# A change to a kernel

A Trainium2 kernel in raw Bass. Each change is traced through the code before it is run; then its result is given, and at the end why.

## The inputs

From the reference program:

~~~python
D_MODEL = 1024
BATCH = 1
SEQ = 512
DEPTH = 1
CTX_LEN = 256
GRID_W = 64
N_MOD = 6
ADA_SCALE = 0.5
LN_EPS = 1e-5
DN_ALPHA = (2 * DEPTH) ** 0.25
DN_BETA = (8 * DEPTH) ** -0.25
SSD_HEADS = 8
SSD_HEAD_DIM = 64
SSD_INNER = SSD_HEADS * SSD_HEAD_DIM
SSD_GROUPS = 2
SSD_STATE = 128
SSD_CONV = 3
SSD_CHUNK = 128
SSD_XBC = SSD_INNER + 2 * SSD_GROUPS * SSD_STATE
RWKV_HEADS = 4
RWKV_HEAD_DIM = 64
RWKV_WIDTH = RWKV_HEADS * RWKV_HEAD_DIM
RWKV_DECAY_LORA = 64
RWKV_ICLR_LORA = 64
RWKV_GATE_LORA = 128
RWKV_COLS = 3 * RWKV_WIDTH + 2 * RWKV_DECAY_LORA + 2 * RWKV_ICLR_LORA + RWKV_GATE_LORA
RWKV_LNX_EPS = 64e-5
GLA_HEADS = 4
GLA_KEY_DIM = 32
GLA_VAL_DIM = 64
GLA_K_WIDTH = GLA_HEADS * GLA_KEY_DIM
GLA_V_WIDTH = GLA_HEADS * GLA_VAL_DIM
GLA_GATE_LORA = 16
GLA_GATE_NORMALIZER = 16.0
GLA_CHUNK = 16
MIX_WIDTH = SSD_INNER + RWKV_WIDTH + GLA_V_WIDTH
N_EXPERTS = 64
TOP_K = 8
N_GROUPS = 8
TOPK_GROUPS = 4
EXPERT_DIM = 256
SHARED_DIM = 256
ROUTED_SCALE = 2.5
def setup_inputs(seed=0):
    out = dict(first_inputs(seed))
    for name, value in second_inputs(seed + 1).items():
        if name != "x":
            out[name + "_2"] = value
    return out
def setup_inputs(seed=0):
    import zlib
    import numpy as np
    out = dict(_drawn_inputs(seed))
    spreads = {}
    factors = {'ssd_conv_b': 3.512,
     'ssd_d': 3.195,
     'rwkv_w2': 3.695,
     'rwkv_a0': 6.4,
     'rwkv_kk': 2.67,
     'rwkv_lnx_w': 3.084,
     'rwkv_lnx_b': 4.662,
     'gla_norm_w': 2.88,
     'g_subln_2': 3.53,
     'g_ffn_2': 2.874,
     'g_final_2': 2.796}
    for name, (base, spread) in spreads.items():
        noise = np.random.default_rng([zlib.crc32(name.encode()), seed]).standard_normal(out[name].shape)
        drawn = base * np.exp(spread * noise) if base else spread * noise
        out[name] = jnp.asarray(drawn.astype(out[name].dtype))
    for name, factor in factors.items():
        out[name] = (out[name] * factor).astype(out[name].dtype)
    return out
~~~

## The kernel

This version passes the check below. Parts that the changes do not touch are left out, as marked.

~~~python
import numpy as np
import concourse.bass as bass
from concourse import mybir
from contextlib import ExitStack
F32 = mybir.dt.float32
I32 = mybir.dt.int32
ALU = mybir.AluOpType
ACT = mybir.ActivationFunctionType
AX = mybir.AxisListType
D = 1024
NIN = 3504
E05 = float(np.exp(-0.5))
ALPHA = float(2 ** 0.25)
def _const_mats():
    i = np.arange(128)
    s, t = i[:, None], i[None, :]
    m = {}
    for d in range(2):
        le = (s <= t) if d == 0 else (s >= t)
        lt = (s < t) if d == 0 else (s > t)
        gt = (s > t) if d == 0 else (s < t)
        b64 = s // 64 == t // 64
# ... lines 23 to 41 left out
    m["bd"] = s // 32 == np.arange(256)[None, :] // 64
    m["sw64"] = (s // 64 == t // 64) & ((s % 64 + 32) % 64 == t % 64)
    m["sw32"] = (s // 32 == t // 32) & ((s % 32 + 16) % 32 == t % 32)
    r0 = np.zeros((128, 128))
    r0[0] = 1
    m["row0"] = r0
    out, at, parts = {}, 0, []
# ... lines 49 to 54 left out
def _rope_tables():
    out = []
    for dim in (64, 32):
        half = dim // 2
        inv = 10000.0 ** (-np.arange(0, dim, 2, dtype=np.float32) / np.float32(dim))
        ang = np.arange(512, dtype=np.float32)[:, None] * inv.astype(np.float32)[None, :]
        c, s = np.cos(ang).T, np.sin(ang).T
        p = np.arange(128) % dim
        out.append(c[p % half])
        out.append(np.where((p < half)[:, None], -s[p % half], s[p % half]))
    return np.ascontiguousarray(np.stack(out, 1).astype(np.float32))
COLS = [("conv_w", 24), ("conv_b", 8), ("mu", 36), ("a0", 4), ("kk", 2), ("ka", 2), ("rk", 2),
        ("lnw", 2), ("lnb", 2), ("c", 8), ("cc", 8), ("g_mix", 16), ("g_ffn", 16), ("g_sub", 2),
        ("gla_w", 2), ("ssd_w", 4)]
ROWS = [("dtb", 16), ("alog", 16), ("ssd_d", 8), ("w0", 512), ("gb", 256), ("ln1w", 1024), ("ln1b", 1024),
        ("ln2w", 1024), ("ln2b", 1024), ("rb", 64), ("gfin", 1024), ("lam", 512)]
def _offsets(items):
    o, at = {}, 0
    for n, w in items:
        o[n] = (at, w)
        at += w
    return o, at
CO, CN = _offsets(COLS)
RO, RN = _offsets(ROWS)
class Queues:
    def __init__(self, nc, ctx):
        self.nc, self.ctx = nc, ctx
        self.q = {e: [] for e in ("pe", "act", "dve", "pool", "sp")}
        self.sem = {e: ctx.enter_context(nc.semaphore("s_" + e)) for e in ("pe", "act", "dve", "pool")}
        self.n = {e: 0 for e in self.sem}
        self.seen = {e: {} for e in self.q}
        self.dsem = [ctx.enter_context(nc.semaphore(f"s_dma{i}")) for i in range(48)]
        self.dn = [0] * 48
        self.dnext = 0
    def wait(self, e, *toks):
        for t in toks:
            if t is None:
                continue
            if isinstance(t, list):
                self.wait(e, *t)
                continue
            name, s, v = t
            if self.seen[e].get(name, 0) >= v:
                continue
            self.seen[e][name] = v
            self.q[e].append(lambda eng, s=s, v=v: eng.wait_ge(s, v))
    def op(self, e, fn, *toks, chain=None):
        self.wait(e, *toks)
        if (e != "pe" if chain is None else chain) and self.n[e]:
            self.wait(e, (e, self.sem[e], self.n[e]))
        self.n[e] += 1
        s = self.sem[e]
        self.q[e].append(lambda eng: fn(eng).then_inc(s, 1))
        return (e, s, self.n[e])
    def last(self, e):
        return (e, self.sem[e], self.n[e]) if self.n[e] else None
    def all(self):
        return [self.last(e) for e in self.sem]
    def dma(self, e, fn, *toks):
        i = self.dnext
        self.dnext = (i + 1) % 48
        s = self.dsem[i]
        if self.dn[i]:
            self.wait(e, (f"d{i}", s, self.dn[i]))
        self.wait(e, *toks)
        self.dn[i] += 16
        self.q[e].append(lambda eng: fn(eng).then_inc(s, 16))
        return (f"d{i}", s, self.dn[i])
    def barrier(self, engines=("pe", "act", "dve", "pool")):
        toks = self.all()
        for e in engines:
            self.wait(e, *toks)
    def emit(self):
        block = self.ctx.enter_context(self.nc.Block())
        for e, deco in (("sp", block.sync), ("act", block.scalar), ("dve", block.vector),
                        ("pool", block.gpsimd), ("pe", block.tensor)):
            lst = self.q[e]
            def body(eng, lst=lst):
                for f in lst:
                    f(eng)
            deco(body)
def run(*gens):
    gens = list(gens)
    while gens:
        for g in list(gens):
            try:
                next(g)
            except StopIteration:
                gens.remove(g)
class Ring:
    def __init__(self, K, buf, size):
        self.K, self.buf, self.size, self.pos, self.live = K, buf, size, 0, []
    def take(self, n):
        if self.pos + n > self.size:
            self.pos = 0
        a, b = self.pos, self.pos + n
        self.pos = b
        over = [x for x in self.live if x[0] < b and a < x[1]]
        self.live = [x for x in self.live if not (x[0] < b and a < x[1])]
        ent = [a, b, None]
        self.live.append(ent)
        for x in over:
            assert x[2] is not None, "ring slot still in use"
        return ent, self.buf[:, a:b], [x[2] for x in over]
    def load(self, srcs, n):
        ent, ap, over = self.take(n)
        toks = []
        for o, w, a, src in srcs:
            dst = ap[:, o:o + w]
            if a:
                dst = dst.rearrange("p (a b) -> p a b", a=a)
            toks.append(self.K.dma("sp", lambda e, dst=dst, src=src: e.dma_start(dst, src), over))
        return ent, ap, toks
def build(nc, A, out, DBG=None):
    ctx = ExitStack()
    with ctx:
        _program(nc, ctx, A, out, DBG)
def _program(nc, ctx, A, out, DBG):
    K = Queues(nc, ctx)
    op = K.op
    cmap, _ = _const_mats()
    def sb(name, shape, dt=F32, c=ctx):
        return c.enter_context(nc.sbuf_tensor(name, shape, dt))
    banks = [ctx.enter_context(nc.psum_tensor(f"ps{i}", [128, 512], F32)) for i in range(8)]
    free = [(b, None) for b in banks]
    def bank():
        b, tok = free.pop(0)
        K.wait("pe", tok)
        return b
    def give(b, *toks):
        free.append((b, list(toks)))
    def mm(o, l, r, *toks, start=True, stop=True, after=False):
        return op("pe", lambda e: e.matmul(o, l, r, start=start, stop=stop), *toks, chain=after)
    def tr(o, i, idn, *toks):
        return op("pe", lambda e: e.transpose(o, i, idn), *toks)
    def tt(o, a, b, alu, *toks, e="dve"):
        return op(e, lambda g: g.tensor_tensor(o, a, b, alu), *toks)
    def ts(o, a, s1, s2, o1, o2, *toks, e="dve"):
        if s2 is None:
            return op(e, lambda g: g.tensor_scalar(o, a, s1, None, o1), *toks)
        return op(e, lambda g: g.tensor_scalar(o, a, s1, s2, o1, o2), *toks)
    def stt(o, a, s, b, o1, o2, *toks):
        return op("dve", lambda g: g.scalar_tensor_tensor(out=o, in0=a, scalar=s, in1=b, op0=o1, op1=o2), *toks)
    def act(o, i, f, *toks, bias=None, scale=1.0, accum=None):
        kw = {"scale": scale}
        if bias is not None:
            kw["bias"] = bias
        if accum is not None:
            kw["accum_out"] = accum
        return op("act", lambda g: g.activation(o, i, f, **kw), *toks)
    def copy(o, i, *toks, e="dve"):
        if e == "act":
            return act(o, i, ACT.Copy, *toks)
        return op(e, lambda g: g.tensor_copy(o, i), *toks)
    def memset(o, v, *toks, e="pool"):
        return op(e, lambda g: g.memset(o, v), *toks)
    def recip(o, i, *toks):
        return op("dve", lambda g: g.reciprocal(o, i), *toks)
    def max8(o, i, *toks):
        return op("dve", lambda g: g.max(o, i), *toks)
    def strike(o, m, i, *toks):
        return op("dve", lambda g: g.match_replace(out=o, in_to_replace=m, in_values=i, imm_value=-3e38), *toks)
    def red(o, i, alu, *toks):
        return op("dve", lambda g: g.tensor_reduce(o, i, AX.X, alu), *toks)
    def dump(name, ap, *toks):
        if DBG is None or name not in DBG:
            return
        K.wait("sp", K.all())
        t = K.dma("sp", lambda e: e.dma_start(DBG[name], ap))
        for e in ("pe", "act", "dve", "pool"):
            K.wait(e, t)
    def bc(ap, n):
        return ap.unsqueeze(2).to_broadcast([ap.shape[0], ap.shape[1], n])
    def bcm(ap, n):
        return ap.unsqueeze(1).to_broadcast([ap.shape[0], n, ap.shape[1]])
    csb = sb("csb", [128, A["cst"].shape[1]])
    col = sb("col", [128, CN])
    xt = sb("xt", [128, 4, D])
    RS = 12288
    ringbuf = sb("ring", [128, RS])
    ring = Ring(K, ringbuf, RS)
# ... lines 236 to 238 left out
    def C(name):
        a, w = cmap[name]
        return csb[:, a:a + w]
    def cc(name, j=0, n=1):
        a = CO[name][0] + j
        return col[:, a:a + n]
    ident = C("ident")
    def rowload(dst, name, *toks, e="sp", j=0, n=None):
        a, w = RO[name]
        n = n or w
        src = A["rows"][:, a + j:a + j + n].partition_broadcast(128) if False else A["rows"][0:1, a + j:a + j + n].to_broadcast([128, n])
        return K.dma(e, lambda g: g.dma_start(dst, src), *toks)
    for e in ("pe", "dve", "act", "pool"):
        K.wait(e, t_cst, t_col)
    eps5 = sb("eps5", [128, 4])
    t_eps = memset(eps5[:, 0:1], 1e-5)
    memset(eps5[:, 1:2], 64e-5)
    memset(eps5[:, 2:3], 1e-6)
    t_eps = memset(eps5[:, 3:4], 1.0)
    K.wait("act", t_eps)
    EPS5, EPS64, EPS6, ONE = (eps5[:, j:j + 1] for j in range(4))
    stt6 = sb("stt6", [128, 2, 6])
    mv = sb("mv", [128, 2])
    rstd = sb("rstd", [128, 2])
    def ln_stats(src, *toks):
        for j in range(2):
            op("dve", lambda g, j=j: g.bn_stats(stt6[:, j, :], src[:, j * 512:(j + 1) * 512]), *toks)
        t = op("dve", lambda g: g.bn_aggr(mv[:, :], stt6[:, :, :]))
        t = act(rstd[:, 1:2], mv[:, 1:2], ACT.Sqrt, t, bias=EPS5)
        return recip(rstd[:, 0:1], rstd[:, 1:2], t)
    uT = sb("uT", [128, 8, 768])
    ym = uT[:, :, :].rearrange("p k t -> p (k t)")[:, 0:4096].rearrange("p (k t) -> p k t", k=8)
    modc = sb("modc", [128, 4, 8, 2])
    scv = sb("scv", [128, 8, 2])
    sig = sb("sigc", [128, 16])
    act(sig[:, 0:16], cc("c", 0, 16), ACT.Sigmoid)
    t = tt(sig[:, 0:16], sig[:, 0:16], cc("c", 0, 16), ALU.mult, K.last("act"))
    t_sc = copy(scv[:, :, :], sig[:, 0:16].rearrange("p (b k) -> p k b", b=2))
    def ada(sec, mrow, brow, g12=None):
        tb = K.dma("sp", lambda e: e.dma_start(brow[0:1, :], A["ada_b"][0:1, sec * D:(sec + 1) * D]), K.last("pe"))
        for h in range(2):
            w = sec * D + h * 512
            ent, wap, tk = ring.load([(0, 4096, 8, A["ada_w"][:, w:w + 512].rearrange("(k p) n -> p k n", p=128))], 4096)
            wv = wap.rearrange("p (k n) -> p k n", k=8)
            b = bank()
            mm(b[0:2, :], C("ones")[0:1, 0:2], brow[0:1, h * 512:(h + 1) * 512], tb, tk, t_sc, start=True, stop=False)
            for k in range(8):
                t = mm(b[0:2, :], scv[:, k, :], wv[:, k, :], start=False, stop=(k == 7))
            ent[2] = t
            t = act(mrow[0:2, h * 512:(h + 1) * 512], b[0:2, :], ACT.Copy, t, K.last("pe"))
            give(b, t)
            yield
        slot = {0: 0, 1: 1, 3: 2, 4: 3}.get(sec)
        if slot is not None:
            b = bank()
            for k in range(8):
                t = tr(b[:, 2 * k:2 * k + 2], mrow[0:2, k * 128:(k + 1) * 128], ident[0:2, 0:2], t)
            yield
            t = ts(modc[:, slot, :, :].rearrange("p k b -> p (k b)"), b[:, 0:16], 1.0 if slot in (1, 3) else 0.0, None, ALU.add, None, t)
            give(b, t)
        else:
            for h in range(2):
                b = bank()
                t = mm(b[:, :], C("row0")[0:2, :], mrow[0:2, h * 512:(h + 1) * 512], t)
                t2 = act(g12[:, 0 if sec == 2 else 1, h * 512:(h + 1) * 512], b[:, :], ACT.Copy, t)
                give(b, t2)
        yield
    with ExitStack() as s0:
# ... lines 307 to 324 left out
    xn = sb("xn", [128, 2, D], c=uctx)
    t_ctx = K.dma("sp", lambda e: e.dma_start(ctxt[:, :, :], A["ctx"].rearrange("(b p) d -> p b d", p=128)), K.all())
    t_mod = K.last("dve")
    xnt = [None, None]
    for b6 in range(6):
        src = ctxt[:, b6, :] if b6 < 2 else xt[:, b6 - 2, :]
        ln_stats(src, t_x, t_ctx)
        ts(xn[:, b6 % 2, :], src, mv[:, 0:1], rstd[:, 0:1], ALU.subtract, ALU.mult, xnt[b6 % 2])
        tn = K.last("dve")
        s = 1 if b6 < 2 else 0
        for hf in range(2):
# ... lines 336 to 354 left out
    def wload(c0, n):
        ent, wap, tk = ring.load([(0, 8 * n, 8, A["w_in"][:, c0:c0 + n].rearrange("(k p) n -> p k n", p=128))], 8 * n)
        return ent, wap.rearrange("p (k n) -> p k n", k=8), tk
    def proj_tok(wv, lo, n, b6, tk):
        b = bank()
        for k in range(8):
            t = mm(b[:, 0:n], uT[:, k, b6 * 128:(b6 + 1) * 128], wv[:, k, lo:lo + n], t_u, tk, start=(k == 0), stop=(k == 7))
        return b, t
    def proj_ch(wv, lo, n, tk, ctxtoo=True):
        b = bank()
        for k in range(8):
            t = mm(b[0:n, :], wv[:, k, lo:lo + n], uT[:, k, 256:768], t_u, tk, start=(k == 0), stop=(k == 7))
        b2 = None
        if ctxtoo:
            b2 = bank()
            for k in range(8):
                t = mm(b2[0:n, 0:256], wv[:, k, lo:lo + n], uT[:, k, 0:256], start=(k == 0), stop=(k == 7))
        return b, b2, t
    ent, wv, tk = wload(1536, 16)
# ... lines 374 to 377 left out
    ent[2] = K.last("pe")
# ... lines 379 to 381 left out
    act(sp1, sp1, ACT.Exp, scale=-1.0)
    t = act(sp1, sp1, ACT.Ln, bias=ONE)
    t_dt = stt(dtf, dtf, 0.0, sp1, ALU.max, ALU.add, t)
    ent, wv, tk = wload(0, 512)
# ... lines 386 to 389 left out
    ent[2] = K.last("pe")
    ent, wv, tk = wload(3248, 256)
# ... lines 392 to 395 left out
    ent[2] = K.last("pe")
    ent, wv, tk = wload(2832, 384)
# ... lines 398 to 401 left out
    b, b2, t = proj_ch(wv, 0, 128, tk)
    t1 = copy(gkT[:, 256:768], b[:, :], t, e="act")
    t2 = copy(gkT[:, 0:256], b2[:, 0:256], t, e="act")
    give(b, t1)
    give(b2, t2)
    ent[2] = K.last("pe")
    ent, wv, tk = wload(2704, 128)
    b, _, t = proj_ch(wv, 0, 128, tk, False)
    t1 = act(gqT[:, :], b[:, :], ACT.Copy, t, scale=32 ** -0.5)
    give(b, t1)
    ent[2] = t
    ent, wv, tk = wload(3216, 32)
    b, b2, t = proj_ch(wv, 0, 32, tk)
    t1 = copy(gdT[:, 256:768], b[0:32, :], t, e="act")
    t2 = copy(gdT[:, 0:256], b2[0:32, 0:256], t, e="act")
    give(b, t1)
    give(b2, t2)
    ent[2] = t
# ... lines 420 to 428 left out
        ent, wv, tk = wload(c0, w)
# ... lines 430 to 461 left out
        ent[2] = K.last("pe")
# ... lines 463 to 467 left out
    FW = [0, 1, 2, 3, 4, 5]
    BW = [1, 0, 5, 4, 3, 2]
    ORD = (FW, BW)
# ... lines 471 to 476 left out
    big, scr, over = ring.take(8704)
# ... lines 478 to 502 left out
        t1 = act(xst[:, u, :], b[:, :], ACT.Copy, t, K.last("dve"))
# ... lines 504 to 507 left out
        t2 = act(btk[:, u, :], b[:, 0:256], ACT.Copy, t)
# ... lines 509 to 572 left out
    seen = set()
# ... lines 574 to 604 left out
    big, scr, over = ring.take(8704)
# ... lines 606 to 618 left out
    t1 = K.dma("sp", lambda e: e.dma_start(gux[:, :], A["gux"]), K.all())
    t2 = K.dma("sp", lambda e: e.dma_start(gbr[:, :], A["rows"][0:1, RO["gb"][0]:RO["gb"][0] + 256]), K.all())
# ... lines 621 to 631 left out
    act(gf, gf, ACT.Exp, scale=-1.0)
# ... lines 633 to 635 left out
    def gla_unit(d, b6, first, s_in):
# ... lines 637 to 643 left out
        t3 = ts(cq[:, :], b[:, 0:128], 640.0, -640.0, ALU.min, ALU.max, t, K.last("act"))
        pe0 = K.last("pe")
        t2 = act(eq[:, 3, :], b[:, 384:512], ACT.Exp, t, pe0, K.last("dve"), scale=1.0 / 16)
# ... lines 647 to 657 left out
        S = Sg[:, d, :, :]
# ... lines 659 to 701 left out
    seen = set()
# ... lines 703 to 753 left out
        for lo, n_ in ((0, 512), (512, 256)):
# ... lines 755 to 761 left out
        for lo, n_ in ((0, 512), (512, 256)):
# ... lines 763 to 780 left out
    big, scr, over = ring.take(8192)
# ... lines 782 to 785 left out
    OPC = scr[:, 4096:5120].rearrange("p (a q t) -> p a q t", a=4, q=2)
    OPT = scr[:, 5120:6144].rearrange("p (a c) -> p a c", a=4)
    BV = sb("BV", [128, 256], c=s4)
    U0 = sb("U0", [128, 256], c=s4)
    TK = sb("TK", [128, 2, 128], c=s4)
    SA = sb("SA", [128, 256], c=s4)
    Hr = sb("Hr", [128, 2, 2, 64], c=s4)
    memset(Hr[:, :, :, :], 0.0, e="dve")
    def v4(x):
        return x.rearrange("p (h t) -> p h t", h=4)
    def hp(h):
        return slice(64 * (h % 2), 64 * (h % 2) + 64), h // 2
    def rw_unit(d, b6, first):
# ... lines 799 to 832 left out
        t_t = t
        def prod(i, j, msk, dst):
            b = bank()
            for h in (0, 2, 1, 3):
                ps_, q = hp(h)
                t = mm(b[:, h * 128:(h + 1) * 128], OPC[ps_, i, q, :], OPC[ps_, j, q, :], t_c, after=h == 1)
            t = tt(dst[:, :, :], v4(b[:, :]), bcm(C(msk), 4), ALU.mult, t)
            give(b, t)
            return t
# ... lines 842 to 915 left out
    seen = set()
# ... lines 917 to 925 left out
    t5 = tmp[:, 0:512]
    t6 = tmp2[:, 0:512]
    X = slice(256, 768)
# ... lines 929 to 956 left out
    K.barrier()
    s3.close()
    m1.close()
    g12 = sb("g12", [128, 2, D])
    with ExitStack() as s0:
        mrow = sb("mrow2", [2, D], c=s0)
        brow = sb("brow2", [1, D], c=s0)
        for s in (2, 3, 4, 5):
            run(ada(s, mrow, brow, g12))
        K.barrier()
    m2 = ExitStack()
    hT = sb("hT", [128, 8, 512], c=m2)
    fac = sb("fac", [128, 4, D], c=m2)
    wtok = sb("wtok", [128, 4, 64], c=m2)
    m3 = ExitStack()
    lnr = sb("lnr", [128, 4, D], c=m3)
    xn = sb("xn2", [128, 2, D], c=m3)
    rwt = sb("rwt", [128, 8, 64], c=m3)
    rb = sb("rb", [128, 64], c=m3)
    sel = sb("sel", [128, 64], c=m3)
    sco = sb("sco", [128, 64], c=m3)
    m8 = sb("m8", [128, 8, 8], c=m3)
    gs = sb("gs", [128, 32], c=m3)
    K.wait("sp", K.all())
    tl = [rowload(lnr[:, 0, :], "ln1w"), rowload(lnr[:, 1, :], "ln1b"),
          K.dma("sp", lambda e: e.dma_start(rwt[:, :, :], A["router_w"].rearrange("(k p) n -> p k n", p=128))),
          rowload(rb[:, :], "rb")]
    def out_proj(W, i, src, dst_fn):
        pass
    ents = []
    for hf in range(2):
        ent, wap, tk = ring.load([(0, 4096, 8, A["w_out"][:, hf * 512:(hf + 1) * 512].rearrange("(k p) n -> p k n", p=128))], 4096)
        wv = wap.rearrange("p (k n) -> p k n", k=8)
# ... lines 990 to 998 left out
        ent[2] = K.last("pe")
    def layer_norm(x, w, bb, *toks):
        ln_stats(x, *toks)
        ts(x, x, mv[:, 0:1], rstd[:, 0:1], ALU.subtract, ALU.mult)
        tt(x, x, w, ALU.mult, *toks)
        return tt(x, x, bb, ALU.add)
    xnt = [None, None]
    for i in range(4):
        layer_norm(xt[:, i, :], lnr[:, 0, :], lnr[:, 1, :], *tl)
        ln_stats(xt[:, i, :])
        tn = ts(xn[:, i % 2, :], xt[:, i, :], mv[:, 0:1], rstd[:, 0:1], ALU.subtract, ALU.mult, xnt[i % 2])
        for hf in range(2):
            b = bank()
            for k in range(4):
                t = tr(b[:, k * 128:(k + 1) * 128], xn[:, i % 2, (hf * 4 + k) * 128:(hf * 4 + k + 1) * 128], ident, tn)
            xnt[i % 2] = t
            for k in range(4):
                kk = hf * 4 + k
                t2 = act(hT[:, kk, i * 128:(i + 1) * 128], b[:, k * 128:(k + 1) * 128], ACT.Identity, t,
                         bias=modc[:, 2, kk, 0:1], scale=modc[:, 3, kk, 0:1])
            give(b, t2)
    t_h = K.last("act")
    dump("x1", xt[:, :, :])
    dump("hT", hT[:, :, :])
    for i in range(4):
# ... lines 1024 to 1037 left out
        tt(s3_, s3_, bc(gs[:, 24:32], 8), ALU.add)
        max8(gs[:, 8:16], sel[:, :])
        strike(sel[:, :], gs[:, 8:16], sel[:, :])
        ts(sel[:, :], sel[:, :], -2e38, None, ALU.is_lt, None)
        tt(sel[:, :], sel[:, :], sco[:, :], ALU.mult)
        red(gs[:, 0:1], sel[:, :], ALU.add)
        recip(gs[:, 1:2], gs[:, 0:1])
        ts(wtok[:, i, :], sel[:, :], gs[:, 1:2], 2.5, ALU.mult, ALU.mult)
    dump("wtok", wtok[:, :, :])
    K.barrier()
    m3.close()
    m4 = ExitStack()
    hid = sb("hid", [128, 2, 2, 512], c=m4)
    gsl = sb("gsl", [128, 2, 512], c=m4)
    hrel = [None, None]
    gi = 0
    for e in range(65):
        src = A["ew"][e] if e < 64 else A["sw"]
        ent, wap, tk = ring.load([(0, 6144, 0, src)], 6144)
        w1 = wap[:, 0:2048].rearrange("p (k n) -> p k n", k=8)
        w3 = wap[:, 2048:4096].rearrange("p (k n) -> p k n", k=8)
        w2 = wap[:, 4096:6144].rearrange("p (k n) -> p k n", k=2)
        H = hid[:, e % 2, :, :]
        for f in range(2):
            b = bank()
            for k in range(8):
                t = mm(b[:, :], w1[:, k, f * 128:(f + 1) * 128], hT[:, k, :], tk, t_h, start=(k == 0), stop=(k == 7))
            b2 = bank()
            for k in range(8):
                t2 = mm(b2[:, :], w3[:, k, f * 128:(f + 1) * 128], hT[:, k, :], start=(k == 0), stop=(k == 7))
            g = gsl[:, gi % 2, :]
            t = act(g, b[:, :], ACT.Silu, t, hrel[gi % 2])
            give(b, t)
            t = tt(H[:, f, :], g, b2[:, :], ALU.mult, t, t2)
            hrel[gi % 2] = t
            give(b2, t)
            gi += 1
        t_h2 = t
        for i in range(4):
            for n_ in range(2):
                b = bank()
                for f in range(2):
                    t = mm(b[:, :], H[:, f, i * 128:(i + 1) * 128], w2[:, f, n_ * 512:(n_ + 1) * 512], t_h2, start=(f == 0), stop=(f == 1))
                o = fac[:, i, n_ * 512:(n_ + 1) * 512]
                if e == 0:
                    t = ts(o, b[:, :], wtok[:, i, 0:1], None, ALU.mult, None, t)
                elif e < 64:
                    t = stt(o, b[:, :], wtok[:, i, e:e + 1], o, ALU.mult, ALU.add, t)
                else:
                    t = tt(o, b[:, :], o, ALU.add, t)
                give(b, t)
        ent[2] = K.last("pe")
    dump("fac", fac[:, :, :])
    K.barrier()
    m4.close()
# ... lines 1093 to 1102 left out
    m2.close()
    m6 = ExitStack()
    hT = sb("hT2", [128, 8, 512], c=m6)
    xn = sb("xn3", [128, D], c=m6)
    rope = sb("rope", [128, 4, 512], c=m6)
    t_rope = K.dma("sp", lambda e: e.dma_start(rope[:, :, :], A["rope"]), K.all())
    lamr = sb("lamr", [128, 512], c=m6)
    lms = sb("lms", [128, 8], c=m6)
# ... lines 1111 to 1122 left out
        tt(lms[:, 6 + l:7 + l], lms[:, 5:6], lms[:, 4:5], ALU.subtract, K.last("act"))
        ts(lms[:, 6 + l:7 + l], lms[:, 6 + l:7 + l], -li, None, ALU.add, None)
    def rms_rows(x, *toks):
        act(xn[:, :], x, ACT.Square, K.last("dve"), K.last("pe"), *toks, accum=mv[:, 0:1])
        act(rstd[:, 1:2], mv[:, 0:1], ACT.Sqrt, bias=EPS6, scale=1.0 / D)
        return recip(rstd[:, 0:1], rstd[:, 1:2], K.last("act"))
    def rms_T(gname, l):
        for i in range(4):
            rms_rows(xt[:, i, :])
            tn = ts(xn[:, :], xt[:, i, :], rstd[:, 0:1], None, ALU.mult, None, K.last("pe"))
            for hf in range(2):
                b = bank()
                for k in range(4):
                    t = tr(b[:, k * 128:(k + 1) * 128], xn[:, (hf * 4 + k) * 128:(hf * 4 + k + 1) * 128], ident, tn)
                for k in range(4):
                    kk = hf * 4 + k
                    t2 = act(hT[:, kk, i * 128:(i + 1) * 128], b[:, k * 128:(k + 1) * 128], ACT.Copy, t,
                             scale=cc(gname, l * 8 + kk))
                give(b, t2)
        return K.last("act")
    for l in range(2):
        t_h = rms_T("g_mix", l)
# ... lines 1145 to 1151 left out
        W2 = A["w_in_2"][l]
        def wl2(c0, n_):
            ent, wap, tk = ring.load([(0, 8 * n_, 8, W2[:, c0:c0 + n_].rearrange("(k p) n -> p k n", p=128))], 8 * n_)
            return ent, wap.rearrange("p (k n) -> p k n", k=8), tk
        rr = [None, None]
        n_ = 0
# ... lines 1158 to 1187 left out
        ent, wv, tk = wl2(3456, 8)
# ... lines 1189 to 1194 left out
        ent[2] = K.last("pe")
# ... lines 1196 to 1198 left out
        big, scr, over = ring.take(2048)
        for e in ("dve", "act", "pool"):
            K.wait(e, over)
        P = scr[:, 0:1024].rearrange("p (a b) -> p a b", a=2)
        PT = scr[:, 1024:2048].rearrange("p (a b c) -> p a b c", a=2, b=4)
        m8b = sb(f"m8b{l}", [128, 8], c=at)
        st = sb(f"st{l}", [128, 16], c=at)
        K.barrier()
        pn = 0
        def softmax(b, ns, bias, slot, k, *toks):
            p_ = P[:, slot, 0:ns]
            t = stt(p_, b[:, 0:ns], 0.125, bias, ALU.mult, ALU.add, *toks)
            give(b, t)
            red(st[:, k:k + 1], p_, ALU.max)
            t = ts(st[:, k:k + 1], st[:, k:k + 1], -1.0, None, ALU.mult, None)
            t = act(p_, p_, ACT.Exp, t, bias=st[:, k:k + 1], accum=st[:, k + 1:k + 2])
            return recip(st[:, k + 2:k + 3], st[:, k + 1:k + 2], t)
        for i in range(4):
            qs = slice(i * 128, (i + 1) * 128)
            ns = 128 * (i + 1)
            S_, W_, B_ = sc[:, 0:ns], wk[:, 0:ns], bi[:, 0:ns]
# ... lines 1220 to 1296 left out
        for hf in range(2):
# ... lines 1298 to 1313 left out
        gsl = sb(f"gsl{l}", [128, 2, 512], c=ff)
        t_h = rms_T("g_ffn", l)
# ... lines 1316 to 1336 left out
        for hf in range(2):
# ... lines 1338 to 1356 left out
    for i in range(4):
        rms_rows(xt[:, i, :])
        t = stt(xt[:, i, :], xt[:, i, :], rstd[:, 0:1], gfr, ALU.mult, ALU.mult, t_gf)
        t_o = K.dma("sp", lambda e, i=i: e.dma_start(od[:, i, :], xt[:, i, :]), t)
        K.wait("sp", t_o)
    for i in range(48):
        if K.dn[i]:
            K.wait("sp", (f"d{i}", K.dsem[i], K.dn[i]))
    m6.close()
    K.emit()
def _layout(I):
    a = {k: np.asarray(v) for k, v in I.items()}
    def colp(v):
        return v.reshape(-1, 128).T
# ... lines 1371 to 1383 left out
    def bdiag(x, n):
        k, m = x.shape[1:]
        o = np.zeros((n, 2 * m), x.dtype)
        for i in range(2):
            o[i * k:(i + 1) * k, i * m:(i + 1) * m] = x[i]
        return o
    def expert(w1, w3, w2):
        n = w1.shape[0]
        f = lambda w, k: w.reshape(n, k, 128, -1).transpose(0, 2, 1, 3).reshape(n, 128, -1)
        return np.concatenate([f(w1, 8), f(w3, 8), f(w2, 2)], 2)
    W = a["w_in_2"]
    ik = W[:, :, 1792:1824]
    w_in_2 = np.concatenate([W[:, :, 0:1024], W[:, :, 1832:2856], W[:, :, 1536:1792], ik, ik, ik, ik,
# ... lines 1397 to 1409 left out
def _declare(nc, arrays):
    return {k: nc.dram_tensor("in_" + k, v.shape, mybir.dt.from_np(v.dtype), kind="ExternalInput").ap()
            for k, v in arrays.items()}
def kernel(**inputs):
    import concourse.bacc as _bacc
    from concourse.bass_utils import run_bass_kernel_spmd as _run
    nc = _bacc.Bacc("TRN2", target_bir_lowering=False, num_devices=1)
    arrays = _layout(inputs)
    A = _declare(nc, arrays)
    out = nc.dram_tensor("out", (512, 1024), F32, kind="ExternalOutput").ap()
    build(nc, A, out)
    r = _run(nc, [{"in_" + k: v for k, v in arrays.items()}], core_ids=[0])
    return r.results[0]["out"].reshape(1, 512, 1024)
~~~

## The check

Each version is built for the chip and then run in the instruction-level simulator with its race detector on. The run must end, and the outputs must be finite and agree with the reference within bounds. A version can fail by a data race, a semaphore race, a deadlock, NaN or inf, wrong values, a read of memory that it has not written, or a refusal by the build. The simulator fills memory that was never written with NaN and refuses most reads of bytes that still belong to an earlier tile.

## Change 1, to the kernel above

~~~diff
--- before.py
+++ after.py
@@ -42,6 +42,11 @@
     m["bd"] = s // 32 == np.arange(256)[None, :] // 64
     m["sw64"] = (s // 64 == t // 64) & ((s % 64 + 32) % 64 == t % 64)
     m["sw32"] = (s // 32 == t // 32) & ((s % 32 + 16) % 32 == t % 32)
+    m["iota"] = t + 0 * s
+    m["one8"] = np.ones((128, 64))
+    ii = np.arange(128)[:, None]
+    m["ii"] = ii
+    m["tri64"] = (s < t)[:, 0:64]
     r0 = np.zeros((128, 128))
     r0[0] = 1
     m["row0"] = r0
@@ -86,6 +91,7 @@
         self.dsem = [ctx.enter_context(nc.semaphore(f"s_dma{i}")) for i in range(48)]
         self.dn = [0] * 48
         self.dnext = 0
+        self.parts, self.tag = {}, ""
     def wait(self, e, *toks):
         for t in toks:
             if t is None:
@@ -101,29 +107,50 @@
     def op(self, e, fn, *toks, chain=None):
         self.wait(e, *toks)
         if (e != "pe" if chain is None else chain) and self.n[e]:
-            self.wait(e, (e, self.sem[e], self.n[e]))
+            self.wait(e, (self.tag + e, self.sem[e], self.n[e]))
         self.n[e] += 1
         s = self.sem[e]
         self.q[e].append(lambda eng: fn(eng).then_inc(s, 1))
-        return (e, s, self.n[e])
+        return (self.tag + e, s, self.n[e])
     def last(self, e):
-        return (e, self.sem[e], self.n[e]) if self.n[e] else None
+        return (self.tag + e, self.sem[e], self.n[e]) if self.n[e] else None
     def all(self):
         return [self.last(e) for e in self.sem]
     def dma(self, e, fn, *toks):
         i = self.dnext
-        self.dnext = (i + 1) % 48
+        self.dnext = (i + 1) % len(self.dsem)
         s = self.dsem[i]
         if self.dn[i]:
-            self.wait(e, (f"d{i}", s, self.dn[i]))
+            self.wait(e, (f"{self.tag}d{i}", s, self.dn[i]))
         self.wait(e, *toks)
         self.dn[i] += 16
         self.q[e].append(lambda eng: fn(eng).then_inc(s, 16))
-        return (f"d{i}", s, self.dn[i])
+        return (f"{self.tag}d{i}", s, self.dn[i])
     def barrier(self, engines=("pe", "act", "dve", "pool")):
         toks = self.all()
         for e in engines:
             self.wait(e, *toks)
+    def part(self, name):
+        self.saved = (self.q, self.sem, self.n, self.seen, self.dsem, self.dn, self.dnext)
+        new = lambda n: self.ctx.enter_context(self.nc.semaphore(n))
+        if name not in self.parts:
+            self.parts[name] = ({e: new(f"{name}_{e}") for e in self.sem}, {e: 0 for e in self.sem},
+                                [new(f"{name}_d{i}") for i in range(8)], [0] * 8)
+        self.sem, self.n, self.dsem, self.dn = self.parts[name]
+        self.tag = name
+        self.q = {e: [] for e in self.q}
+        self.seen = {e: {} for e in self.q}
+        self.dnext = 0
+    def part_end(self, guard):
+        sub = self.q
+        self.q, self.sem, self.n, self.seen, self.dsem, self.dn, self.dnext = self.saved
+        self.tag = ""
+        for e in self.q:
+            def body(eng, e=e):
+                with guard(e, eng):
+                    for f in sub[e]:
+                        f(eng)
+            self.q[e].append(body)
     def emit(self):
         block = self.ctx.enter_context(self.nc.Block())
         for e, deco in (("sp", block.sync), ("act", block.scalar), ("dve", block.vector),
@@ -268,7 +295,7 @@
         return recip(rstd[:, 0:1], rstd[:, 1:2], t)
     uT = sb("uT", [128, 8, 768])
     ym = uT[:, :, :].rearrange("p k t -> p (k t)")[:, 0:4096].rearrange("p (k t) -> p k t", k=8)
-    modc = sb("modc", [128, 4, 8, 2])
+    modc = sb("modc", [128, 2, 8, 2])
     scv = sb("scv", [128, 8, 2])
     sig = sb("sigc", [128, 16])
     act(sig[:, 0:16], cc("c", 0, 16), ACT.Sigmoid)
@@ -288,7 +315,7 @@
             t = act(mrow[0:2, h * 512:(h + 1) * 512], b[0:2, :], ACT.Copy, t, K.last("pe"))
             give(b, t)
             yield
-        slot = {0: 0, 1: 1, 3: 2, 4: 3}.get(sec)
+        slot = {0: 0, 1: 1}.get(sec)
         if slot is not None:
             b = bank()
             for k in range(8):
@@ -300,7 +327,8 @@
             for h in range(2):
                 b = bank()
                 t = mm(b[:, :], C("row0")[0:2, :], mrow[0:2, h * 512:(h + 1) * 512], t)
-                t2 = act(g12[:, 0 if sec == 2 else 1, h * 512:(h + 1) * 512], b[:, :], ACT.Copy, t)
+                t2 = act(g12[:, {2: 0, 5: 1, 3: 2, 4: 3}[sec], h * 512:(h + 1) * 512], b[:, :], ACT.Identity, t,
+                         bias=1.0 if sec == 4 else 0.0)
                 give(b, t2)
         yield
     with ExitStack() as s0:
@@ -957,7 +985,7 @@
     K.barrier()
     s3.close()
     m1.close()
-    g12 = sb("g12", [128, 2, D])
+    g12 = sb("g12", [128, 4, D])
     with ExitStack() as s0:
         mrow = sb("mrow2", [2, D], c=s0)
         brow = sb("brow2", [1, D], c=s0)
@@ -965,7 +993,14 @@
             run(ada(s, mrow, brow, g12))
         K.barrier()
     m2 = ExitStack()
+    hD = nc.dram_tensor("h_rows", (512, D), F32, kind="Internal").ap()
+    yD = nc.dram_tensor("y_rows", (4096, D), F32, kind="Internal").ap()
+    t_hds = []
     hT = sb("hT", [128, 8, 512], c=m2)
+    w8 = sb("w8", [128, 4, 8], c=m2)
+    msk = sb("msk", [128, 4, 64], c=m2)
+    idx = sb("idx", [128, 96, 2], I32, c=m2)
+    ovi = sb("ovi", [1, 33], I32, c=m2)
     fac = sb("fac", [128, 4, D], c=m2)
     wtok = sb("wtok", [128, 4, 64], c=m2)
     m3 = ExitStack()
@@ -1006,16 +1041,17 @@
     for i in range(4):
         layer_norm(xt[:, i, :], lnr[:, 0, :], lnr[:, 1, :], *tl)
         ln_stats(xt[:, i, :])
-        tn = ts(xn[:, i % 2, :], xt[:, i, :], mv[:, 0:1], rstd[:, 0:1], ALU.subtract, ALU.mult, xnt[i % 2])
+        ts(xn[:, i % 2, :], xt[:, i, :], mv[:, 0:1], rstd[:, 0:1], ALU.subtract, ALU.mult, xnt[i % 2])
+        tt(xn[:, i % 2, :], xn[:, i % 2, :], g12[:, 3, :], ALU.mult)
+        tn = tt(xn[:, i % 2, :], xn[:, i % 2, :], g12[:, 2, :], ALU.add)
+        t_hd = K.dma("sp", lambda e, i=i, xn=xn: e.dma_start(hD[i * 128:(i + 1) * 128, :], xn[:, i % 2, :]), tn)
+        t_hds.append(t_hd)
         for hf in range(2):
             b = bank()
             for k in range(4):
                 t = tr(b[:, k * 128:(k + 1) * 128], xn[:, i % 2, (hf * 4 + k) * 128:(hf * 4 + k + 1) * 128], ident, tn)
-            xnt[i % 2] = t
-            for k in range(4):
-                kk = hf * 4 + k
-                t2 = act(hT[:, kk, i * 128:(i + 1) * 128], b[:, k * 128:(k + 1) * 128], ACT.Identity, t,
-                         bias=modc[:, 2, kk, 0:1], scale=modc[:, 3, kk, 0:1])
+            xnt[i % 2] = [t, t_hd]
+            t2 = act(hT[:, hf * 4:hf * 4 + 4, i * 128:(i + 1) * 128], v4(b[:, :]), ACT.Copy, t)
             give(b, t2)
     t_h = K.last("act")
     dump("x1", xt[:, :, :])
@@ -1038,55 +1074,260 @@
         tt(s3_, s3_, bc(gs[:, 24:32], 8), ALU.add)
         max8(gs[:, 8:16], sel[:, :])
         strike(sel[:, :], gs[:, 8:16], sel[:, :])
-        ts(sel[:, :], sel[:, :], -2e38, None, ALU.is_lt, None)
-        tt(sel[:, :], sel[:, :], sco[:, :], ALU.mult)
+        ts(msk[:, i, :], sel[:, :], -2e38, None, ALU.is_lt, None)
+        tt(sel[:, :], msk[:, i, :], sco[:, :], ALU.mult)
         red(gs[:, 0:1], sel[:, :], ALU.add)
         recip(gs[:, 1:2], gs[:, 0:1])
         ts(wtok[:, i, :], sel[:, :], gs[:, 1:2], 2.5, ALU.mult, ALU.mult)
     dump("wtok", wtok[:, :, :])
     K.barrier()
     m3.close()
+    BIG = 1048576.0
     m4 = ExitStack()
-    hid = sb("hid", [128, 2, 2, 512], c=m4)
+    BF = mybir.dt.bfloat16
+    rk = sb("rk", [128, 4, 96], c=m4)
+    jr = sb("jr", [128, 4, 64], c=m4)
+    val = sb("val", [128, 4, 96, 4], BF, c=m4)
+    eT = sb("eT", [64, 2, 512], c=m4)
+    ot = sb("ot", [64, 3, 32], c=m4)
+    nb = sb("nb", [64, 8], c=m4)
+    Pm = sb("Pm", [128, 3, 4, 128], BF, c=m4)
+    ixf = sb("ixf", [128, 96, 2], c=m4)
+    j8 = sb("j8", [128, 8, 64], c=m4)
+    iota = C("iota")
+    b = bank()
+    for i in range(4):
+        for i2 in range(i):
+            mm(b[:, 64 * i:64 * i + 64], C("ones"), msk[:, i2, :], K.last("dve"), start=(i2 == 0), stop=False)
+        t = mm(b[:, 64 * i:64 * i + 64], C("g128_1"), msk[:, i, :], K.last("dve"), start=(i == 0), stop=True)
+    mf = msk[:, :, :]
+    ts(rk[:, :, 0:64], mf, -BIG, BIG, ALU.mult, ALU.add)
+    t = tt(rk[:, :, 0:64], rk[:, :, 0:64], b[:, 0:256].rearrange("p (i e) -> p i e", i=4), ALU.add, t)
+    give(b, t)
+    for i in range(4):
+        op("dve", lambda g, i=i: g.tensor_tensor_scan(jr[:, i, :], C("one8"), msk[:, i, :], 0.0, ALU.mult, ALU.add))
+    tt(jr[:, :, :], jr[:, :, :], mf, ALU.subtract)
+    for i in range(4):
+        tt(j8[:, :, :], bcm(jr[:, i, :], 8), bc(iota[:, 0:8], 64), ALU.is_equal)
+        tt(j8[:, :, :], j8[:, :, :], bcm(wtok[:, i, :], 8), ALU.mult)
+        red(w8[:, i, :], j8[:, :, :], ALU.add)
+    b = bank()
+    for i in range(4):
+        t = mm(b[0:64, 0:1], msk[:, i, :], C("ones")[:, 0:1], start=(i == 0), stop=(i == 3))
+    ts(nb[:, 0:1], b[0:64, 0:1], 128.5, None, ALU.is_gt, None, t)
+    ts(nb[:, 1:2], b[0:64, 0:1], 256.5, None, ALU.is_gt, None)
+    t = ts(nb[:, 2:3], b[0:64, 0:1], 384.5, None, ALU.is_gt, None)
+    give(b, t)
+    tt(nb[:, 3:4], nb[:, 0:1], nb[:, 1:2], ALU.add)
+    t = tt(nb[:, 3:4], nb[:, 3:4], nb[:, 2:3], ALU.add)
+    b = bank()
+    t = mm(b[0:64, 0:1], C("tri64")[0:64, :], nb[:, 3:4], t)
+    t = copy(nb[:, 4:5], b[0:64, 0:1], t)
+    give(b, t)
+    tt(nb[:, 5:6], nb[:, 4:5], nb[:, 3:4], ALU.add)
+    O = ot[:, 0, :]
+    i32_ = iota[0:64, 0:32]
+    ts(O, i32_, nb[:, 4:5], None, ALU.is_ge, None)
+    ts(ot[:, 1, :], i32_, nb[:, 5:6], None, ALU.is_lt, None)
+    tt(O, O, ot[:, 1, :], ALU.mult)
+    ts(ot[:, 1, :], i32_, nb[:, 4:5], 1.0, ALU.subtract, ALU.add)
+    stt(ot[:, 1, :], ot[:, 1, :], -128.0, O, ALU.mult, ALU.mult)
+    t_O = K.last("dve")
+    b = bank()
+    mm(b[0:1, 0:32], C("ii")[0:64, :], O, t_O)
+    t = mm(b[0:1, 32:33], nb[:, 3:4], C("ones")[0:64, 0:1])
+    t_ov = copy(ovi[0:1, :], b[0:1, 0:33], t)
+    give(b, t_ov)
+    for q, src in enumerate((rk[:, :, 0:64], jr[:, :, :])):
+        b = bank()
+        for i in range(4):
+            t = tr(b[0:64, i * 128:(i + 1) * 128], src[:, i, :], ident, t_O)
+        t = copy(eT[:, q, :], b[0:64, :], t, e="act")
+        give(b, t)
+    b = bank()
+    for i in range(4):
+        mm(b[:, 32 * i:32 * i + 32], eT[:, 0, i * 128:(i + 1) * 128], O, t, start=True, stop=False)
+        t1 = mm(b[:, 32 * i:32 * i + 32], C("ones")[0:64, :], ot[:, 1, :], start=False, stop=True)
+    for i in range(4):
+        t2 = mm(b[:, 128 + 32 * i:160 + 32 * i], eT[:, 1, i * 128:(i + 1) * 128], O)
+    copy(rk[:, :, 64:96], b[:, 0:128].rearrange("p (i e) -> p i e", i=4), t2)
+    copy(val[:, :, 64:96, 2], b[:, 128:256].rearrange("p (i e) -> p i e", i=4))
+    copy(val[:, :, 0:64, 2], jr[:, :, :])
+    t = K.last("dve")
+    give(b, t)
+    memset(val[:, :, :, 3], 1.0, e="dve")
+    for i in range(4):
+        memset(val[:, i, :, 0], float(i), e="dve")
+        ts(val[:, i, :, 1], iota[:, 0:96], 0.0, C("ii"), ALU.mult, ALU.add)
+    t_val = K.last("dve")
+    bi_ = bank()
+    pmr = [None] * 3
+    pmt = [None] * 96
+    for n_ in range(96):
+        t = tt(Pm[:, n_ % 3, :, :], bcm(iota, 4), bc(rk[:, :, n_], 128), ALU.is_equal, pmr[n_ % 3])
+        for i in range(4):
+            t = mm(bi_[:, 4 * n_:4 * n_ + 4], Pm[:, n_ % 3, i, :], val[:, i, n_, :], t, t_val, start=(i == 0), stop=(i == 3))
+        pmr[n_ % 3] = t
+    R4 = bi_[:, 0:384].rearrange("p (b c) -> p b c", c=4)
+    off = sb("off", [128, 96], c=m4)
+    cvi = sb("cvi", [128, 96, 4], c=m4)
+    t = copy(cvi[:, :, :], R4, t)
+    give(bi_, t)
+    ts(off[:, :], cvi[:, :, 3], -BIG, BIG, ALU.mult, ALU.add)
+    stt(ixf[:, :, 0], cvi[:, :, 0], 128.0, cvi[:, :, 1], ALU.mult, ALU.add)
+    stt(ixf[:, :, 1], ixf[:, :, 0], 8.0, cvi[:, :, 2], ALU.mult, ALU.add)
+    tt(ixf[:, :, :], ixf[:, :, :], bc(off[:, :], 2), ALU.add)
+    t_ix = copy(idx[:, :, :], ixf[:, :, :])
+    dump("idx", ixf[:, :, :])
+    K.barrier()
+    m4.close()
+    m4 = ExitStack()
+    hid = sb("hid", [128, 2, 512], c=m4)
     gsl = sb("gsl", [128, 2, 512], c=m4)
-    hrel = [None, None]
-    gi = 0
-    for e in range(65):
-        src = A["ew"][e] if e < 64 else A["sw"]
-        ent, wap, tk = ring.load([(0, 6144, 0, src)], 6144)
-        w1 = wap[:, 0:2048].rearrange("p (k n) -> p k n", k=8)
-        w3 = wap[:, 2048:4096].rearrange("p (k n) -> p k n", k=8)
-        w2 = wap[:, 4096:6144].rearrange("p (k n) -> p k n", k=2)
-        H = hid[:, e % 2, :, :]
-        for f in range(2):
-            b = bank()
-            for k in range(8):
-                t = mm(b[:, :], w1[:, k, f * 128:(f + 1) * 128], hT[:, k, :], tk, t_h, start=(k == 0), stop=(k == 7))
-            b2 = bank()
-            for k in range(8):
-                t2 = mm(b2[:, :], w3[:, k, f * 128:(f + 1) * 128], hT[:, k, :], start=(k == 0), stop=(k == 7))
-            g = gsl[:, gi % 2, :]
-            t = act(g, b[:, :], ACT.Silu, t, hrel[gi % 2])
+    hg = sb("hg", [128, 3, D], c=m4)
+    hgT = sb("hgT", [128, 2, 8, 128], c=m4)
+    hd2 = sb("hd2", [128, 2, 256], c=m4)
+    hdT = sb("hdT", [128, 2, 2, 128], c=m4)
+    sl = sb("sl", [128, 2, 256], c=m4)
+    yb = sb("yb", [128, 3, D], c=m4)
+    t_hg = memset(hg[:, :, :], 0.0)
+    K.wait("pool", t_hds, t_ix)
+    def block(n_, load_w, st):
+        g3, g2 = n_ % 3, n_ % 2
+        t_g = K.dma("pool", lambda e: e.indirect_dma_start(
+            out=hg[:, g3, :], out_offset=None, in_=hD, in_offset=bass.IndirectOffsetOnAxis(ap=idx[:, n_, 0:1], axis=0),
+            bounds_check=511, oob_is_err=False), st["hg"][g3])
+        yield
+        for q in range(2):
+            b = bank()
+            for k in range(4):
+                t = tr(b[:, k * 128:(k + 1) * 128], hg[:, g3, (q * 4 + k) * 128:(q * 4 + k + 1) * 128], ident, t_g, t_hg)
+            t2 = copy(hgT[:, g2, 4 * q:4 * q + 4, :], v4(b[:, :]), t, st["hgT"][g2], e="act" if q else "dve")
+            if q == 0:
+                ta = t2
+            give(b, t2)
+        st["hg"][g3] = t
+        yield
+        e1, wa, tk1 = load_w(0, 4096)
+        wv = wa.rearrange("p (k n) -> p k n", k=8)
+        b = bank()
+        for k in range(8):
+            t = mm(b[:, :], hgT[:, g2, k, :], wv[:, k, :], ta, t2, tk1, start=(k == 0), stop=(k == 7))
+        e1[2] = t
+        st["hgT"][g2] = t
+        t3 = act(sl[:, g2, :], b[:, 0:256], ACT.Silu, t, st["sl"][g2])
+        t4 = tt(hd2[:, g2, :], sl[:, g2, :], b[:, 256:512], ALU.mult, t3, st["hd2"][g2])
+        st["sl"][g2] = t4
+        give(b, t4)
+        yield
+        b = bank()
+        for q in range(2):
+            t = tr(b[:, q * 128:(q + 1) * 128], hd2[:, g2, q * 128:(q + 1) * 128], ident, t4)
+        st["hd2"][g2] = t
+        t = act(hdT[:, g2, :, :], b[:, 0:256].rearrange("p (q s) -> p q s", q=2), ACT.Copy, t, st["hdT"][g2])
+        give(b, t)
+        yield
+        e2, wb, tk2 = load_w(4096, 2048)
+        w2 = wb.rearrange("p (k n) -> p k n", k=2)
+        te = []
+        for q in range(2):
+            b = bank()
+            for k in range(2):
+                t5 = mm(b[:, :], hdT[:, g2, k, :], w2[:, k, q * 512:(q + 1) * 512], t, tk2, start=(k == 0), stop=(k == 1))
+            t6 = copy(yb[:, g3, q * 512:(q + 1) * 512], b[:, :], t5, st["yb"][g3], e="act" if q else "dve")
+            te.append(t6)
+            give(b, t6)
+        e2[2] = t5
+        st["hdT"][g2] = t5
+        t_s = K.dma("pool", lambda e: e.indirect_dma_start(
+            out=yD, out_offset=bass.IndirectOffsetOnAxis(ap=idx[:, n_, 1:2], axis=0), in_=yb[:, g3, :], in_offset=None,
+            bounds_check=4095, oob_is_err=False), *te)
+        st["yb"][g3] = t_s
+        st["all"].append(t_s)
+        yield
+    def fresh():
+        return {"hg": [None] * 3, "hgT": [None] * 2, "sl": [None] * 2, "hd2": [None] * 2, "hdT": [None] * 2,
+                "yb": [None] * 3, "all": []}
+    def static_w(e):
+        return lambda lo, n: ring.load([(0, n, 0, A["ew"][e][:, lo:lo + n])], n)
+    st = fresh()
+    live = []
+    for n_ in range(64 + 4):
+        for g in list(live):
+            if next(g, None) is None and g.gi_frame is None:
+                live.remove(g)
+        if n_ < 64:
+            g = block(n_, static_w(n_), st)
+            next(g)
+            live.append(g)
+    for g in live:
+        for _ in g:
+            pass
+    ent, wap, tk = ring.load([(0, 6144, 0, A["sw"])], 6144)
+    wv = wap[:, 0:4096].rearrange("p (k n) -> p k n", k=8)
+    w2 = wap[:, 4096:6144].rearrange("p (k n) -> p k n", k=2)
+    for f in range(2):
+        b = bank()
+        for k in range(8):
+            t = mm(b[:, :], wv[:, k, f * 128:(f + 1) * 128], hT[:, k, :], tk, t_h, start=(k == 0), stop=(k == 7))
+        b2 = bank()
+        for k in range(8):
+            t2 = mm(b2[:, :], wv[:, k, 256 + f * 128:384 + f * 128], hT[:, k, :], start=(k == 0), stop=(k == 7))
+        t = act(gsl[:, f, :], b[:, :], ACT.Silu, t)
+        give(b, t)
+        t = tt(hid[:, f, :], gsl[:, f, :], b2[:, :], ALU.mult, t, t2)
+        give(b2, t)
+    t_h2 = t
+    for i in range(4):
+        for n_ in range(2):
+            b = bank()
+            for f in range(2):
+                t = mm(b[:, :], hid[:, f, i * 128:(i + 1) * 128], w2[:, f, n_ * 512:(n_ + 1) * 512], t_h2, start=(f == 0), stop=(f == 1))
+            t = copy(fac[:, i, n_ * 512:(n_ + 1) * 512], b[:, :], t, e="act")
             give(b, t)
-            t = tt(H[:, f, :], g, b2[:, :], ALU.mult, t, t2)
-            hrel[gi % 2] = t
-            give(b2, t)
-            gi += 1
-        t_h2 = t
-        for i in range(4):
-            for n_ in range(2):
-                b = bank()
-                for f in range(2):
-                    t = mm(b[:, :], H[:, f, i * 128:(i + 1) * 128], w2[:, f, n_ * 512:(n_ + 1) * 512], t_h2, start=(f == 0), stop=(f == 1))
-                o = fac[:, i, n_ * 512:(n_ + 1) * 512]
-                if e == 0:
-                    t = ts(o, b[:, :], wtok[:, i, 0:1], None, ALU.mult, None, t)
-                elif e < 64:
-                    t = stt(o, b[:, :], wtok[:, i, e:e + 1], o, ALU.mult, ALU.add, t)
-                else:
-                    t = tt(o, b[:, :], o, ALU.add, t)
-                give(b, t)
-        ent[2] = K.last("pe")
+    ent[2] = K.last("pe")
+    K.barrier(("pe", "act", "dve", "pool", "sp"))
+    for e in K.q:
+        K.wait(e, t_ov, st["all"])
+    nreg = {}
+    def load_n(e):
+        def f(eng):
+            nreg[e] = eng.alloc_register("over_" + e)
+            eng.reg_load(nreg[e], ovi[0:1, 32:33])
+        K.q[e].append(f)
+    for e in K.q:
+        load_n(e)
+    ent, scr, over = ring.take(6144)
+    K.wait("sp", over)
+    mfree = free[:]
+    for i in range(32):
+        K.part("ov")
+        free[:] = [(b, None) for b in banks]
+        def dyn_w(lo, n, i=i, scr=scr):
+            def f(eng):
+                v = eng.value_load(ovi[0:1, i:i + 1], min_val=0, max_val=63)
+                return eng.dma_start(scr[:, lo:lo + n], A["ew"][bass.ds(v, 1), :, lo:lo + n].rearrange("o p n -> p (o n)"))
+            return [0, 0, None], scr[:, lo:lo + n], [K.dma("sp", f)]
+        so = fresh()
+        for _ in block(64 + i, dyn_w, so):
+            pass
+        for e in K.q:
+            K.wait(e, K.all(), so["all"])
+        K.part_end(lambda e, eng, i=i: eng.If_cmp(nreg[e], i, "IS_GT"))
+    free[:] = mfree
+    ent[2] = K.all()
+    K.barrier()
+    m4.close()
+    m4 = ExitStack()
+    yr = sb("yr", [128, 2, 4, D], c=m4)
+    yv = yD.rearrange("(i p j) d -> i p j d", p=128, j=8)
+    yt = [None, None]
+    for i in range(4):
+        for q in range(2):
+            t = K.dma("sp", lambda e, i=i, q=q: e.dma_start(yr[:, q, :, :], yv[i, :, 4 * q:4 * q + 4, :]), yt[q])
+            for j in range(4):
+                t2 = stt(fac[:, i, :], yr[:, q, j, :], w8[:, i, 4 * q + j:4 * q + j + 1], fac[:, i, :], ALU.mult, ALU.add, t)
+            yt[q] = t2
     dump("fac", fac[:, :, :])
     K.barrier()
     m4.close()
@@ -1103,8 +1344,8 @@
     m2.close()
     m6 = ExitStack()
     hT = sb("hT2", [128, 8, 512], c=m6)
-    xn = sb("xn3", [128, D], c=m6)
-    rope = sb("rope", [128, 4, 512], c=m6)
+    xn = g12[:, 1, :]
+    rope = g12[:, 2:4, :].rearrange("p a (b n) -> p (a b) n", b=2)
     t_rope = K.dma("sp", lambda e: e.dma_start(rope[:, :, :], A["rope"]), K.all())
     lamr = sb("lamr", [128, 512], c=m6)
     lms = sb("lms", [128, 8], c=m6)
@@ -1123,13 +1364,13 @@
         tt(lms[:, 6 + l:7 + l], lms[:, 5:6], lms[:, 4:5], ALU.subtract, K.last("act"))
         ts(lms[:, 6 + l:7 + l], lms[:, 6 + l:7 + l], -li, None, ALU.add, None)
     def rms_rows(x, *toks):
-        act(xn[:, :], x, ACT.Square, K.last("dve"), K.last("pe"), *toks, accum=mv[:, 0:1])
+        act(xn, x, ACT.Square, K.last("dve"), K.last("pe"), *toks, accum=mv[:, 0:1])
         act(rstd[:, 1:2], mv[:, 0:1], ACT.Sqrt, bias=EPS6, scale=1.0 / D)
         return recip(rstd[:, 0:1], rstd[:, 1:2], K.last("act"))
     def rms_T(gname, l):
         for i in range(4):
             rms_rows(xt[:, i, :])
-            tn = ts(xn[:, :], xt[:, i, :], rstd[:, 0:1], None, ALU.mult, None, K.last("pe"))
+            tn = ts(xn, xt[:, i, :], rstd[:, 0:1], None, ALU.mult, None, K.last("pe"))
             for hf in range(2):
                 b = bank()
                 for k in range(4):
@@ -1390,7 +1631,8 @@
     def expert(w1, w3, w2):
         n = w1.shape[0]
         f = lambda w, k: w.reshape(n, k, 128, -1).transpose(0, 2, 1, 3).reshape(n, 128, -1)
-        return np.concatenate([f(w1, 8), f(w3, 8), f(w2, 2)], 2)
+        w13 = np.concatenate([w1.reshape(n, 8, 128, -1), w3.reshape(n, 8, 128, -1)], 3)
+        return np.concatenate([w13.transpose(0, 2, 1, 3).reshape(n, 128, -1), f(w2, 2)], 2)
     W = a["w_in_2"]
     ik = W[:, :, 1792:1824]
     w_in_2 = np.concatenate([W[:, :, 0:1024], W[:, :, 1832:2856], W[:, :, 1536:1792], ik, ik, ik, ik,
~~~

### Trace

1. Hunks in order.
- `_const_mats` gains `iota`, `one8`, `ii` and `tri64`: 128+64+1+64 = 257 columns of `csb`.
- `Queues` gains a tag, `part` and `part_end`, with 4+8 more semaphores.
- `modc` shrinks to two slots. Sections 3 and 4 of `ada` now write `g12[:, 2]` and `g12[:, 3]`, and `g12` grows to four rows.
- New DRAM tensors `h_rows` and `y_rows`; new tiles `w8`, `msk`, `idx`, `ovi`.
- The layer-norm loop modulates `xn` on DVE and stores it by DMA to `hD`.
- The router keeps `msk`.
- A first `m4` builds the ranks and indices. A second `m4` runs 64 gathered blocks, the shared expert and 32 guarded blocks. A third reads `yD` back.
- Later `xn` and `rope` become views of `g12`. The weight layout interleaves w1 and w3.

2. Semaphores: 4+48 become 64 with the part's 12, below the 256 on the core, of which some are reserved. Does a part skipped at run time leave counts wrong? `K.n` grows at build time for all 32 parts, but the guard is `nreg > i`. After the first skipped part every later one is skipped too, so no executed part waits on a skipped count. After `part_end` the main counters return. Closed by `self.saved` and the monotone guard.

3. Part to part: one block issues four DMAs, on slots d0 (gather), d1 and d2 (weights) and d3 (scatter). Part 1 waits for value 16 on each before reuse. At a part's end every engine waits `K.all(), so["all"]`, so `scr`, `hg` and the banks reset by `free[:] = [(b, None) ...]` are quiet. Before part 0 the five-engine barrier and `st["all"]` do the same.

4. `ada`: for sec 4, `bias=1.0` under `ACT.Identity` gives 1+scale in `g12[:, 3]`; sec 3 gives the shift in `g12[:, 2]`. The loop multiplies by row 3 and adds row 2, matching the old scale and bias. Sections 2 and 5 keep rows 0 and 1. The values agree.

5. Rank arithmetic. For i=0 one matmul with start; for i=3 three `ones` matmuls and then `g128_1` with start False. The groups run one after another in one bank, so a later start clears bits of finished columns only. Whether `g128_1` is strictly lower lies in the left-out part of `_const_mats`. Unselected tokens hold BIG and never equal iota 0..127. For block n_=64+k with O set, rank minus 128·(k−start+1) is the local rank. With O zero the whole column is 0, every token matches slot 0 and the index is meaningless, but that part is skipped. The bf16 operands are at most 127, hence exact.

6. Static blocks: in trip 0 `next(g)` issues the gather. Trip 1 runs the transposes of block 0 and gathers block 1. Trip 3 gathers into `hg[:, 0]` waiting `st["hg"][0]`, the last transpose of block 0, already set. Ring entries get `e1[2]` and `e2[2]` in the same stage that takes them, so the ring assertion holds. The last trips, 64 to 67, drain the generators.

7. New DMA readers of `xn`. Who waits for `t_hd`? The loop sets `xnt[i % 2] = [t, t_hd]`. At i=2 DVE waits for the DMA of i=0, at i=3 for that of i=1. The DMAs of i=2 (reading `xn[:, 0]`) and i=3 (reading `xn[:, 1]`) have no further trip. Next come the router, `K.barrier()` and `m3.close()`. Is the barrier enough? It uses `self.all()`, which is `self.last(e) for e in self.sem`: pe, act, dve and pool only. It holds no DMA token. The only later wait on `t_hds` is `K.wait("pool", t_hds, t_ix)`.

8. Does something overwrite those bytes before that wait? From the base of `m3`, `lnr` takes 16384 bytes per partition, `xn[:, 0]` is 16384 to 20480 and `xn[:, 1]` 20480 to 24576. From the same base the first `m4` stacks: rk 1536, jr to 2560, val to 5632, eT to 9728, ot to 10112, nb to 10144, Pm to 13216, ixf to 13984, j8 to 16032, off to 16416, cvi to 17952. So `copy(cvi[:, :, :], R4, t)` on DVE writes bytes that the i=2 store reads. Its waits are PE and DVE tokens; none derives from `t_hds[2]`.

9. Could padding move `cvi` away? Then consider the second `m4`: hid to 4096, gsl to 8192, hg to 20480. `t_hg = memset(hg[:, :, :], 0.0)` covers all of `xn[:, 0]` and stands one line before `K.wait("pool", t_hds, t_ix)`. The pool has waited only on compute semaphores. Could a DMA slot reuse order it? That wait lands on SP, 48 DMAs later, and only the store of i=3 is issued between. The Trainium skill's DMA page says only the full completion semaphore tells that a transfer is over. The store and the memset are unordered.

10. Memset against gather. The gather into `hg[:, 0]` is issued from pool with `st["hg"][0]` = None. `K.dma` adds no wait on the engine's own last op, unlike `K.op`, and `t_hg` is given only to the PE transposes. The Trainium skill's GPSIMD page says completion gates whoever waits on the semaphore and does not hold back the next Pool instruction; two Q7 cores write the descriptors. The memset spans 3072 columns and the gather writes the same rows, with no wait on the memset between them. A second unordered pair.

11. Remaining places. `hD` is read after pool waits all of `t_hds`. The reads of `yD` come after SP waited on the scatters, in the main stream and inside the parts. `rope` into `g12` waits `K.all()`. The `m4` space total depends on the unseen width of `csb` and cannot be formed.

12. Weighing: the store of `xn[:, 0]` against the later tiles on its bytes (steps 8 and 9), and the pool memset against the first gather (step 10), have no ordering path in the printed lines on any schedule. The arithmetic and the guarded parts appear sound. The race detector should report unordered accesses to SBUF; the first met is likely the `cvi` or `hg` overwrite. The doubt is whether the detector takes pool issue order, or the long gap after the store, as enough.

Verdict before the run: it fails with a data race (chance of passing: 19 in 100).

### Result

The version failed with a data race.

~~~text
RaceCondition: Single-core race (core 0)
WRITE(cvi) without proper synchronization with prior op READ(xn2) that updates s_dma2 to 32, but this WRITE only waited on s_dma2 >= 16. The prior op is SDMA packets on HWDGE queue of SP (qSPDynamicHW) engines 0,1,2,3,4,5,6,7,8,9,10,11,12,13,14,15 (#50 on engine 0).
Prior Instruction I-143 :  SP DMACopy wait:S[s_dve]>=1046 out=[dt.float32@h_rows_set+262144:[[1024, 128], [1, 1024]]] in=[dt.float32@xn2_set:[[2048, 128], [1, 1024]]] queue=qSPDynamicHW mode=Copy oob_is_err=True cce_op=AluOpType.bypass single_packet=False ant_dge_precooked=True  update:S[s_dma2]+=16
Current Instruction I-10156 : DVE TensorCopy wait:S[s_dve]>=1288 out=[dt.float32@cvi_set:[[384, 128], [1, 384]]] in=[dt.float32@ps5_set:[[512, 128], [1, 384]]]  update:S[s_dve]++1
~~~

## Why change 1 failed

Another version passed the same check. Against the failing version (the hunks that bear on the fault; 5 others are left out):

~~~diff
--- before.py
+++ after.py
@@ -1081,6 +1083,8 @@
         ts(wtok[:, i, :], sel[:, :], gs[:, 1:2], 2.5, ALU.mult, ALU.mult)
     dump("wtok", wtok[:, :, :])
     K.barrier()
+    for e in K.sem:
+        K.wait(e, t_hds)
     m3.close()
     BIG = 1048576.0
     m4 = ExitStack()
@@ -1191,7 +1195,7 @@
     sl = sb("sl", [128, 2, 256], c=m4)
     yb = sb("yb", [128, 3, D], c=m4)
     t_hg = memset(hg[:, :, :], 0.0)
-    K.wait("pool", t_hds, t_ix)
+    K.wait("pool", t_hds, t_ix, t_hg)
     def block(n_, load_w, st):
         g3, g2 = n_ % 3, n_ % 2
         t_g = K.dma("pool", lambda e: e.indirect_dma_start(
~~~

The i=2 store of modulated rows, `hD[i * 128:(i + 1) * 128, :]` from `xn[:, 0]`, is still open when its bytes are reused. I-143 writes at h_rows+262144, which is 256 rows of 1024, so i=2. The loop waits for a store only through `xnt[i % 2] = [t, t_hd]`, two trips later, so the stores of i=2 and i=3 have no waiter in the loop; the first wait on them is `K.wait("pool", t_hds, t_ix)`, after the `cvi` copy and on pool alone. `K.barrier()` then waits on `self.all()`, which holds pe, act, dve and pool and no DMA token, and `m3.close()` frees `xn2`. The tile `cvi` lands on those bytes, and `t = copy(cvi[:, :, :], R4, t)` writes them having seen only s_dma2 >= 16, where the store brings it to 32.

The added loop `for e in K.sem:` with `K.wait(e, t_hds)` before `m3.close()` makes all four compute engines wait for every store. It cures the fault.

The rule is in the message and on the Trainium skill's DMA page: only the full completion count shows that a transfer is over. Before the change only PE and DVE read `xn2`, and the barrier covered them. On a chip, a late store would put foreign values into `h_rows`. The store waits for s_dve 1046 and the copy for 1288, so the window is wide and actual corruption is unlikely (not run).

The trace in hindsight. Steps 7 and 8 decided it. They name the i=2 store, the barrier without DMA tokens and the `cvi` copy, and the message shows that very pair. The byte sums recount: `off` ends at 16416, `cvi` at 17952, and `xn[:, 0]` spans 16384 to 20480.

Step 9 is false in "The pool has waited only on compute semaphores". `K.wait(e, t_cst, t_col)` already made pool wait on load tokens; neither covers the stores, so the finding stands.

The doubt in step 12, whether the long gap would satisfy the detector, is settled: it does not.

Step 10's second fault, the pool memset against the first gather, is not reported in this run. The passing version lacks it, since it waits on `t_hg` too. Step 5 left `g128_1` open, as its definition is left out.

To carry over. When a change adds a DMA that reads a rotating buffer, check who waits for the last trips' transfers before the buffer is freed, and whether the barrier's token list holds DMA tokens at all.
